# Column order of the wide float32r matmuls, and the SBUF placement of the pools behind the constants

A Trainium2 kernel in Tile, reviewed for correctness before it was run.

## The reference

~~~python
import math
import jax, jax.numpy as jnp
from jax import lax
import numpy as np
D_MODEL = 1024
BATCH = 1
SEQ = 512
DEPTH = 2
ATTN_HEADS_PER_GROUP = 8
ATTN_HEAD_DIM = 128
ATTN_WINDOWS = (128, 512, 2048)
ATTN_DILATIONS = (1, 4, 16)
N_ATTN_GROUPS = 3
ATTN_BLOCK = 128
ROPE_THETA = 500000.0
ROPE_DIM = ATTN_HEAD_DIM // 4
ATTN_QKV_WIDTH = N_ATTN_GROUPS * 3 * ATTN_HEADS_PER_GROUP * ATTN_HEAD_DIM
ATTN_OUT_WIDTH = ATTN_HEADS_PER_GROUP * ATTN_HEAD_DIM
SSM_EXPAND = 2
SSM_D_INNER = SSM_EXPAND * D_MODEL
SSM_HEAD_DIM = 64
SSM_HEADS = SSM_D_INNER // SSM_HEAD_DIM
SSM_STATE = 128
SSM_GROUPS = 8
SSM_CONV = 4
SSM_CHUNK = 128
SSM_CONV_DIM = SSM_D_INNER + 2 * SSM_GROUPS * SSM_STATE
SSM_IN_WIDTH = SSM_D_INNER + SSM_CONV_DIM + SSM_HEADS
D_FF = 2816
FFN_CONV = 3
NORM_EPS = 1e-5
kernel_name = "hybrid_dilated_attn_mamba2_convffn"
def rmsnorm(x, w):
    xf = x.astype(jnp.float32)
    y = xf * lax.rsqrt(jnp.mean(xf * xf, axis=-1, keepdims=True) + NORM_EPS)
    return (y * w.astype(jnp.float32)).astype(x.dtype)
def gated_group_rmsnorm(y, z, w, groups):
    g = y.astype(jnp.float32) * jax.nn.silu(z.astype(jnp.float32))
    shp = g.shape
    g = g.reshape(shp[:-1] + (groups, shp[-1] // groups))
    g = g * lax.rsqrt(jnp.mean(g * g, axis=-1, keepdims=True) + NORM_EPS)
    return g.reshape(shp) * w.astype(jnp.float32)
def causal_depthwise_conv(x, w, b):
    k = w.shape[0]
    y = lax.conv_general_dilated(
        x, w[:, None, :].astype(x.dtype), window_strides=(1,), padding=[(k - 1, 0)],
        dimension_numbers=("NWC", "WIO", "NWC"), feature_group_count=x.shape[-1])
    return y + b.astype(x.dtype)
def rope_tables(seq):
    pos = jnp.arange(seq, dtype=jnp.float32)
    inv_freq = ROPE_THETA ** (-jnp.arange(0, ROPE_DIM, 2, dtype=jnp.float32) / ROPE_DIM)
    ang = pos[:, None] * inv_freq[None, :]
    return jnp.cos(ang), jnp.sin(ang)
def apply_partial_rope(t, cos, sin):
    t = t.astype(jnp.float32)
    half = ROPE_DIM // 2
    c = cos[:, None, None, :]
    s = sin[:, None, None, :]
    x1 = t[..., :half]
    x2 = t[..., half:ROPE_DIM]
    return jnp.concatenate([x1 * c - x2 * s, x2 * c + x1 * s, t[..., ROPE_DIM:]], axis=-1)
def dilated_window_attention(q, k, v, dilation, steps):
    bsz, s, h, hd = q.shape
    length = s // dilation
    nb = -(-length // ATTN_BLOCK)
    lp = nb * ATTN_BLOCK
    def to_strided(t):
        t = t.reshape(bsz, length, dilation, h, hd).transpose(0, 2, 3, 1, 4)
        t = jnp.pad(t, ((0, 0), (0, 0), (0, 0), (0, lp - length), (0, 0)))
        return t.reshape(bsz, dilation, h, nb, ATTN_BLOCK, hd)
    def with_prev(t):
        prev = jnp.pad(t, ((0, 0), (0, 0), (0, 0), (1, 0), (0, 0), (0, 0)))[:, :, :, :-1]
        return jnp.concatenate([prev, t], axis=-2)
    qb = to_strided(q)
    kk = with_prev(to_strided(k))
    vv = with_prev(to_strided(v))
    scores = jnp.einsum("brhnqe,brhnke->brhnqk", qb, kk) * (hd ** -0.5)
    n_idx = jnp.arange(nb)[:, None, None]
    i_idx = jnp.arange(ATTN_BLOCK)[None, :, None]
    j_idx = jnp.arange(2 * ATTN_BLOCK)[None, None, :]
    delta = ATTN_BLOCK + i_idx - j_idx
    key_pos = (n_idx - 1) * ATTN_BLOCK + j_idx
    allowed = (delta >= 0) & (delta <= steps) & (key_pos >= 0)
    scores = jnp.where(allowed, scores, -jnp.inf)
    m = jnp.max(scores, axis=-1, keepdims=True)
    p = jnp.exp(scores - m)
    den = jnp.sum(p, axis=-1, keepdims=True)
    o = jnp.einsum("brhnqk,brhnke->brhnqe", p, vv) / den
    lse = (m + jnp.log(den))[..., 0]
    o = o.reshape(bsz, dilation, h, lp, hd)[:, :, :, :length]
    o = o.transpose(0, 3, 1, 2, 4).reshape(bsz, s, h, hd)
    lse = lse.reshape(bsz, dilation, h, lp)[:, :, :, :length]
    lse = lse.transpose(0, 3, 1, 2).reshape(bsz, s, h)
    return o, lse
def dilated_attention_mixer(h, w_qkv, w_o, cos, sin):
    bsz, s, _ = h.shape
    qkv = (h @ w_qkv).reshape(bsz, s, N_ATTN_GROUPS, 3, ATTN_HEADS_PER_GROUP, ATTN_HEAD_DIM)
    q = apply_partial_rope(qkv[:, :, :, 0], cos, sin)
    k = apply_partial_rope(qkv[:, :, :, 1], cos, sin)
    v = qkv[:, :, :, 2].astype(jnp.float32)
    outs, lses = [], []
    for g in range(N_ATTN_GROUPS):
        dil = ATTN_DILATIONS[g]
        o_g, lse_g = dilated_window_attention(q[:, :, g], k[:, :, g], v[:, :, g], dil,
                                              ATTN_WINDOWS[g] // dil)
        outs.append(o_g)
        lses.append(lse_g)
    wts = jax.nn.softmax(jnp.stack(lses, axis=2), axis=2)
    o = jnp.einsum("bsgh,bsghe->bshe", wts, jnp.stack(outs, axis=2))
    return o.reshape(bsz, s, ATTN_OUT_WIDTH).astype(h.dtype) @ w_o
def ssd_chunked_scan(x, dt, a, bm, cm):
    b, s, h, p = x.shape
    g, n = bm.shape[2], bm.shape[3]
    r = h // g
    c = s // SSM_CHUNK
    q = SSM_CHUNK
    x = x.reshape(b, c, q, g, r, p)
    dt = dt.reshape(b, c, q, g, r)
    bm = bm.reshape(b, c, q, g, n)
    cm = cm.reshape(b, c, q, g, n)
    a_dt = dt * a.reshape(g, r)
    a_cs = jnp.cumsum(a_dt, axis=2)
    xdt = x * dt[..., None]
    seg = a_cs[:, :, :, None] - a_cs[:, :, None, :]
    causal = jnp.tril(jnp.ones((q, q), dtype=bool))[:, :, None, None]
    lmat = jnp.exp(jnp.where(causal, seg, -jnp.inf))
    cb = jnp.einsum("bcign,bcjgn->bcijg", cm, bm)
    y_diag = jnp.einsum("bcijgr,bcjgrp->bcigrp", cb[..., None] * lmat, xdt)
    decay = jnp.exp(a_cs[:, :, -1:] - a_cs)
    states = jnp.einsum("bcjgn,bcjgr,bcjgrp->bcgrpn", bm, decay, xdt)
    chunk_decay = jnp.exp(a_cs[:, :, -1])
    def step(state, inp):
        st_c, dec_c = inp
        return state * dec_c[..., None, None] + st_c, state
    init = jnp.zeros((b, g, r, p, n), dtype=x.dtype)
    _, prev = lax.scan(step, init, (jnp.moveaxis(states, 1, 0), jnp.moveaxis(chunk_decay, 1, 0)))
    prev = jnp.moveaxis(prev, 0, 1)
    y_off = jnp.einsum("bcign,bcgrpn->bcigrp", cm, prev) * jnp.exp(a_cs)[..., None]
    return (y_diag + y_off).reshape(b, s, h, p)
def ssd_mixer(h, w_in, conv_w, conv_b, dt_bias, a_log, d_skip, norm_w, w_out):
    bsz, s, _ = h.shape
    gn = SSM_GROUPS * SSM_STATE
    zxbcdt = h @ w_in
    z = zxbcdt[..., :SSM_D_INNER]
    xbc = zxbcdt[..., SSM_D_INNER:SSM_D_INNER + SSM_CONV_DIM]
    dt_raw = zxbcdt[..., SSM_D_INNER + SSM_CONV_DIM:]
    xbc = jax.nn.silu(causal_depthwise_conv(xbc, conv_w, conv_b))
    xs = xbc[..., :SSM_D_INNER].reshape(bsz, s, SSM_HEADS, SSM_HEAD_DIM).astype(jnp.float32)
    bm = xbc[..., SSM_D_INNER:SSM_D_INNER + gn].reshape(bsz, s, SSM_GROUPS, SSM_STATE)
    cm = xbc[..., SSM_D_INNER + gn:].reshape(bsz, s, SSM_GROUPS, SSM_STATE)
    dt = jax.nn.softplus(dt_raw.astype(jnp.float32) + dt_bias.astype(jnp.float32))
    a = -jnp.exp(a_log.astype(jnp.float32))
    y = ssd_chunked_scan(xs, dt, a, bm.astype(jnp.float32), cm.astype(jnp.float32))
    y = y + d_skip.astype(jnp.float32)[:, None] * xs
    y = gated_group_rmsnorm(y.reshape(bsz, s, SSM_D_INNER), z, norm_w, SSM_GROUPS)
    return y.astype(h.dtype) @ w_out
def conv_ffn(h, w_up, conv_w, conv_b, w_down):
    u = causal_depthwise_conv(h @ w_up, conv_w, conv_b)
    gate, up = u[..., :D_FF], u[..., D_FF:]
    return (jax.nn.silu(gate) * up) @ w_down
def setup_inputs(seed: int = 0) -> dict:
    key = jax.random.key(seed)
    ks = jax.random.split(key, 20)
    n_attn = (DEPTH + 1) // 2
    n_ssm = DEPTH // 2
    f32 = jnp.float32
    def nrm(k, shape, scale):
        return jax.random.normal(k, shape, dtype=f32) * scale
    u = jax.random.uniform(ks[7], (n_ssm, SSM_HEADS), dtype=f32)
    dt0 = jnp.exp(u * (math.log(0.1) - math.log(0.001)) + math.log(0.001))
    dt0 = jnp.maximum(dt0, 1e-4)
    dt_bias = dt0 + jnp.log(-jnp.expm1(-dt0))
    a_log = jnp.log(jax.random.uniform(ks[8], (n_ssm, SSM_HEADS), dtype=f32, minval=1.0, maxval=16.0))
    return {
        "x": nrm(ks[0], (BATCH, SEQ, D_MODEL), 1.0),
        "mix_norm_w": 1.0 + nrm(ks[1], (DEPTH, D_MODEL), 0.02),
        "attn_w_qkv": nrm(ks[2], (n_attn, D_MODEL, ATTN_QKV_WIDTH), D_MODEL ** -0.5),
        "attn_w_o": nrm(ks[3], (n_attn, ATTN_OUT_WIDTH, D_MODEL), ATTN_OUT_WIDTH ** -0.5),
        "ssm_w_in": nrm(ks[4], (n_ssm, D_MODEL, SSM_IN_WIDTH), D_MODEL ** -0.5),
        "ssm_conv_w": nrm(ks[5], (n_ssm, SSM_CONV, SSM_CONV_DIM), SSM_CONV ** -0.5),
        "ssm_conv_b": nrm(ks[6], (n_ssm, SSM_CONV_DIM), 0.01),
        "ssm_dt_bias": dt_bias,
        "ssm_a_log": a_log,
        "ssm_d": 1.0 + nrm(ks[9], (n_ssm, SSM_HEADS), 0.1),
        "ssm_norm_w": 1.0 + nrm(ks[10], (n_ssm, SSM_D_INNER), 0.02),
        "ssm_w_out": nrm(ks[11], (n_ssm, SSM_D_INNER, D_MODEL), SSM_D_INNER ** -0.5),
        "ffn_norm_w": 1.0 + nrm(ks[12], (DEPTH, D_MODEL), 0.02),
        "ffn_w_up": nrm(ks[13], (DEPTH, D_MODEL, 2 * D_FF), D_MODEL ** -0.5),
        "ffn_conv_w": nrm(ks[14], (DEPTH, FFN_CONV, 2 * D_FF), FFN_CONV ** -0.5),
        "ffn_conv_b": nrm(ks[15], (DEPTH, 2 * D_FF), 0.01),
        "ffn_w_down": nrm(ks[16], (DEPTH, D_FF, D_MODEL), D_FF ** -0.5),
        "final_norm_w": 1.0 + nrm(ks[17], (D_MODEL,), 0.02),
    }
def reference(x, mix_norm_w, attn_w_qkv, attn_w_o, ssm_w_in, ssm_conv_w, ssm_conv_b,
              ssm_dt_bias, ssm_a_log, ssm_d, ssm_norm_w, ssm_w_out, ffn_norm_w, ffn_w_up,
              ffn_conv_w, ffn_conv_b, ffn_w_down, final_norm_w):
    cos, sin = rope_tables(x.shape[1])
    for i in range(DEPTH):
        h = rmsnorm(x, mix_norm_w[i])
        j = i // 2
        if i % 2 == 0:
            x = x + dilated_attention_mixer(h, attn_w_qkv[j], attn_w_o[j], cos, sin)
        else:
            x = x + ssd_mixer(h, ssm_w_in[j], ssm_conv_w[j], ssm_conv_b[j], ssm_dt_bias[j],
                              ssm_a_log[j], ssm_d[j], ssm_norm_w[j], ssm_w_out[j])
        h = rmsnorm(x, ffn_norm_w[i])
        x = x + conv_ffn(h, ffn_w_up[i], ffn_conv_w[i], ffn_conv_b[i], ffn_w_down[i])
    return rmsnorm(x, final_norm_w)
_drawn_inputs = setup_inputs
def setup_inputs(seed=0):
    import zlib
    import numpy as np
    out = dict(_drawn_inputs(seed))
    spreads = {}
    factors = {'ssm_conv_b': 5.482, 'ssm_norm_w': 4.131, 'ffn_conv_b': 5.106, 'final_norm_w': 2.876}
    for name, (base, spread) in spreads.items():
        noise = np.random.default_rng([zlib.crc32(name.encode()), seed]).standard_normal(out[name].shape)
        drawn = base * np.exp(spread * noise) if base else spread * noise
        out[name] = __import__('jax').numpy.asarray(drawn.astype(out[name].dtype))
    for name, factor in factors.items():
        out[name] = (out[name] * factor).astype(out[name].dtype)
    return out
~~~

## The kernel before

This version passed the check below.

~~~python
import math
from contextlib import ExitStack
import numpy as np
import concourse.bass as bass
import concourse.tile as tile
from concourse import mybir
from concourse._compat import with_exitstack
F32 = mybir.dt.float32
F32R = mybir.dt.float32r
AF = mybir.ActivationFunctionType
ALU = mybir.AluOpType
P = 128
S = 512
D = 1024
KD = D // P
DFF = 2816
NFF = DFF // P
NH = 8
NG = 3
DIL = 4
HD = 128
ROPE = 32
THETA = 500000.0
NSH = 32
NSG = 8
NCH = S // P
EPS = 1e-5
NEG = -1e30
FF_PARTS = ((0, 8), (8, 8), (16, 6))
C_MIX = 0
C_FFN = C_MIX + 2 * KD
C_FIN = C_FFN + 2 * KD
C_GN = C_FIN + KD
C_SCW = C_GN + 16
C_SCB = C_SCW + 32 * 4
C_FCW = C_SCB + 32
C_FCB = C_FCW + 2 * 44 * 3
C_DSK = C_FCB + 2 * 44
C_DTB = C_DSK + 16
C_ALG = C_DTB + NSH
C_END = C_ALG + NSH
SWAP = [(i + 16) % 32 for i in range(32)]
@with_exitstack
def trunk(ctx: ExitStack, tc: tile.TileContext, A, out):
    nc = tc.nc
    V, SC, G, T = nc.vector, nc.scalar, nc.gpsimd, nc.tensor
    dma = nc.sync.dma_start
    cp = ctx.enter_context(tc.tile_pool(name="cp", bufs=1))
    wr = ctx.enter_context(tc.tile_pool(name="wr", bufs=3))
    wh = ctx.enter_context(tc.tile_pool(name="wh", bufs=4))
    k2 = ctx.enter_context(tc.tile_pool(name="k2", bufs=2))
    sm = ctx.enter_context(tc.tile_pool(name="sm", bufs=4))
    ps = ctx.enter_context(tc.tile_pool(name="ps", bufs=3, space=bass.MemoryType.PSUM))
    att = tc.tile_pool(name="att", bufs=2)
    s3 = att.__enter__()
    def mm_bank(name):
        return ps.tile([P, 512], F32, tag="mm", name=name, bufs=3)
    def aux_bank(name):
        return ps.tile([P, 512], F32, tag="aux", name=name, bufs=3)
    def side_bank(name):
        return ps.tile([P, 512], F32, tag="side", name=name, bufs=2)
    def t2(name, tag, bufs, pool=k2, dtype=F32):
        return pool.tile([P, 512], dtype, tag=tag, name=name, bufs=bufs)
    def high_low(name):
        return t2(f"{name}h", "hl", 16, dtype=F32R), t2(f"{name}l", "hl", 16, dtype=F32R)
    par = cp.tile([P, C_END], F32, tag="par", name="par")
    ident = cp.tile([P, P], F32, tag="ident", name="ident")
    tri = cp.tile([P, P], F32, tag="tri", name="tri")
    ones = cp.tile([P, P], F32, tag="ones", name="ones")
    mhalf = cp.tile([P, 4], F32, tag="mhalf", name="mhalf")
    rcol = cp.tile([P, 4], F32, tag="rcol", name="rcol")
    xh = [cp.tile([P, S], F32R, tag=f"xh{k}", name=f"xh{k}") for k in range(KD)]
    xl = [cp.tile([P, S], F32R, tag=f"xl{k}", name=f"xl{k}") for k in range(KD)]
    rbc = cp.tile([P, S], F32, tag="rbc", name="rbc")
    dma(par[:, :C_FFN], A["par"][:, :C_FFN])
    V.memset(ones, 1.0)
    V.memset(mhalf, -0.5)
    SC.copy(rcol, mhalf)
    def col(c):
        return par[:, c : c + 1]
    def load_unit(src, name, n=1024, pieces=1, low=V):
        raw = wr.tile([P, 1024], F32, tag="raw", name=f"raw_{name}")
        hi = wh.tile([P, 1024], F32R, tag="hi", name=f"hi_{name}")
        lo = wh.tile([P, 1024], F32R, tag="lo", name=f"lo_{name}")
        for i in range(pieces):
            s = slice(i * n // pieces, (i + 1) * n // pieces)
            dma(raw[:, s], src[:, s])
            if pieces > 1:
                V.tensor_copy(hi[:, s], raw[:, s])
            else:
                SC.copy(hi[:, s], raw[:, s])
            low.tensor_tensor(lo[:, s], raw[:, s], hi.bitcast(F32)[:, s], op=ALU.subtract)
        return hi, lo
    def mm3(dst, hi, lo, at, rh, rl, first, last):
        w_h = hi[:, at * P : (at + 1) * P]
        w_l = lo[:, at * P : (at + 1) * P]
        T.matmul(dst, w_h, rh, start=first, stop=False)
        T.matmul(dst, w_h, rl, start=False, stop=False)
        T.matmul(dst, w_l, rh, start=False, stop=last)
    early = {}
    def project(src, name, low=V):
        if name in early:
            return early.pop(name)
        hi, lo = load_unit(src, name, low=low)
        t = mm_bank(name)
        for k in range(KD):
            mm3(t, hi, lo, k, xh[k], xl[k], k == 0, k == KD - 1)
        return t
    def norm_and_project(ssum, srcs):
        units = [(load_unit(src, name), mm_bank(name), name) for src, name in srcs]
        def part(i, ks):
            (hi, lo), t, _ = units[i]
            for k in ks:
                mm3(t, hi, lo, k, xh[k], xl[k], k == 0, k == KD - 1)
        with tc.manual_schedule(engines={mybir.EngineType.PE}):
            part(0, range(KD - 1))
            part(1, range(KD - 1))
            part(0, [KD - 1])
            part(1, [KD - 1])
            inv_rms(ssum, D, rcol)
            part(2, range(5))
            p = along_free(rcol, "rb")
            SC.copy(rbc, p)
            part(2, range(5, KD))
        for _, t, name in units:
            early[name] = t
    def prep(k, src, c_w, ssum):
        SC.activation(xh[k], src, AF.Copy, scale=col(c_w + k))
        V.scalar_tensor_tensor(
            xl[k], src, col(c_w + k), xh[k].bitcast(F32), op0=ALU.mult, op1=ALU.subtract
        )
        square(k, src, ssum)
    def square(k, src, ssum):
        if k == 0:
            SC.activation(ssum, src, AF.Square)
        else:
            sq = t2("sq", "sq", 2)[:, : src.shape[-1]]
            SC.activation(sq, src, AF.Square)
            G.tensor_tensor(ssum, ssum, sq, op=ALU.add)
    def inv_rms(ssum, n, r, more=None):
        p = aux_bank("ss")
        cn = r.shape[-1]
        for j in range(cn):
            js = slice(j * P, (j + 1) * P)
            T.matmul(p[:, j : j + 1], ssum[:, js], ones[:, 0:1], start=True, stop=more is None)
            if more is not None:
                T.matmul(p[:, j : j + 1], more[:, js], ones[:, 0:1], start=False, stop=True)
        ms = sm.tile([P, 4], F32, tag="ms", name="ms")
        V.tensor_scalar(ms[:, :cn], p[:, 0:cn], 1.0 / n, EPS, op0=ALU.mult, op1=ALU.add)
        G.tensor_tensor(r, ms[:, :cn], mhalf[:, :cn], op=ALU.pow)
    def along_free(r, name):
        p = aux_bank(name)
        for j in range(r.shape[-1]):
            T.matmul(
                p[:, j * P : (j + 1) * P], r[:, j : j + 1].to_broadcast([P, P]), ident,
                start=True, stop=True,
            )
        return p
    def down(n, load, ms, operand, kn, done, width=512, depth=1):
        held = []
        def finish():
            m, p, hi, lo, at = held.pop(0)
            mm3(p, hi, lo, at + kn - 1, *operand(kn - 1), kn == 1, True)
            done(m, p)
        for m in ms:
            hi, lo, at = load(m)
            p = mm_bank(f"{n}{m}")[:, :width]
            for c in range(kn - 1):
                mm3(p, hi, lo, at + c, *operand(c), c == 0, False)
            if len(held) == depth:
                finish()
            held.append((m, p, hi, lo, at))
        while held:
            finish()
    vt = {}
    def v_steps(g, half, pieces=1):
        state = {}
        n = f"v{g}{half}"
        def load(u):
            if u not in state:
                state[u] = load_unit(A["wv"][((g - 1) * 2 + half) * 4 + u], f"{n}{u}", pieces=pieces)
            return state[u]
        def step(u):
            if u == 0:
                state["p"] = [mm_bank(f"{n}{j}") for j in range(3)] + [aux_bank(f"{n}3")]
            hi, lo = load(u)
            for j in range(4):
                js = slice(j * P, (j + 1) * P)
                for b in range(2):
                    k = 2 * u + b
                    bs = slice(b * 512, (b + 1) * 512)
                    p = state["p"][j]
                    T.matmul(p, xh[k][:, js], hi[:, bs], start=k == 0, stop=False)
                    T.matmul(p, xl[k][:, js], hi[:, bs], start=False, stop=False)
                    T.matmul(p, xh[k][:, js], lo[:, bs], start=False, stop=k == KD - 1)
            if u == 3:
                tiles = []
                for j in range(4):
                    v = t2(f"{n}_{j}", "v", 12, s3)
                    SC.activation(v, state["p"][j], AF.Copy, scale=rcol[:, j : j + 1])
                    tiles.append(v)
                vt[g, half] = tiles
        return load, [lambda u=u: step(u) for u in range(4)]
    ssum = t2("ssum", "ssum", 2)
    load, first = v_steps(1, 0, 2)
    with tc.manual_schedule(engines={mybir.EngineType.SP}):
        for k in range(KD):
            xp = t2(f"xp{k}", "v", 12, s3)
            dma(xp, A["xp"][k])
            prep(k, xp, C_MIX, ssum)
            if k % 2 == 0:
                load(k // 2)
            elif k < 7:
                first[k // 2]()
        dma(ident, A["ident"])
        dma(par[:, C_FFN:], A["par"][:, C_FFN:])
    inv_rms(ssum, D, rcol)
    first[3]()
    rb = along_free(rcol, "rb")
    SC.copy(rbc, rb)
    cr = t2("cr", "cr", 1, s3)
    sr = t2("sr", "sr", 1, s3)
    dma(cr, A["ropec"])
    dma(sr[0:ROPE, :], A["ropes"])
    mask = s3.tile([P, 512], F32, tag="mask", name="mask", bufs=1)
    dma(mask, A["mask"])
    V.tensor_tensor(cr, cr, rbc, op=ALU.mult)
    V.tensor_tensor(sr[0:ROPE, :], sr[0:ROPE, :], rbc[0:ROPE, :], op=ALU.mult)
    dma(tri, A["tri"])
    for f in v_steps(2, 0)[1]:
        f()
    qk, v0 = {}, {}
    def in_blocks(ap):
        return ap.rearrange("p (n r l) -> p r n l", n=4, r=DIL)
    def by_residue(ap):
        return ap.rearrange("p (r n l) -> p r n l", n=4, r=DIL)
    def qk_step(h, g, c):
        n = f"qk{h}{g}{c}"
        p = project(A["wqk"][h * 7 + 2 * g + c], n)
        t = t2(n, "qk", 10, s3)
        at, of = (in_blocks, by_residue) if g == 0 else ((lambda ap: ap),) * 2
        V.tensor_tensor(at(t), of(p), of(cr), op=ALU.mult)
        rot = t2("rot" + n, "rot", 2, s3)
        R = slice(0, ROPE)
        V.stream_shuffle(rot[R, :], p[R, :], SWAP)
        G.tensor_tensor(rot[R, :], rot[R, :], sr[R, :], op=ALU.mult)
        G.tensor_tensor(at(t)[R], at(t)[R], of(rot)[R], op=ALU.add)
        qk[h, g, c] = t
    def v0_step(h):
        n = f"v0{h}"
        p = project(A["wqk"][h * 7 + 6], n)
        t = t2("t" + n, "vt", 1, s3)
        V.tensor_tensor(in_blocks(t), by_residue(p), by_residue(rbc), op=ALU.mult)
        pv = aux_bank("pv")
        for j in range(4):
            T.transpose(pv[:, j * P : (j + 1) * P], t[:, j * P : (j + 1) * P], ident)
        v0[h] = t2(n, "v0", 2, s3)
        SC.copy(v0[h], pv)
    def qk_steps(h):
        steps = [lambda g=g, c=c: qk_step(h, g, c) for g in range(NG) for c in range(2)]
        return steps + [lambda: v0_step(h)]
    scale = HD ** -0.5
    oh, ol = [], []
    def attend(h):
        q, kk = ([qk[h, g, c] for g in range(NG)] for c in range(2))
        half = h // 4
        es = slice(h % 4 * P, (h % 4 + 1) * P)
        prs, pts = {}, {}
        own = sm.tile([P, 3, 2, 4], F32, tag="own", name="own", bufs=2)
        oth = sm.tile([P, 2, 2, 4], F32, tag="oth", name="oth", bufs=2)
        neg = sm.tile([P, 2, 4], F32, tag="neg", name="neg", bufs=2)
        def scores(i0):
            for i in (i0, i0 + 1):
                sc = side_bank("sc")
                ii = slice(i * P, (i + 1) * P)
                k0 = P if i == 0 else 0
                T.matmul(sc[:, k0:256], q[0][:, ii], kk[0][:, i * P - P + k0 : (i + 1) * P], start=True, stop=True)
                T.matmul(sc[:, 256:384], q[1][:, ii], kk[1][:, ii], start=True, stop=True)
                T.matmul(sc[:, 384:512], q[2][:, ii], kk[2][:, ii], start=True, stop=True)
                pr = t2("pr", "pr", 7, s3)
                prs[i] = pr
                for w, cs in enumerate((slice(k0, 256), slice(256, 512))):
                    V.tensor_tensor_reduce(
                        out=pr[:, cs], in0=sc[:, cs], in1=mask[:, cs], scale=1.0, scalar=NEG * 2,
                        op0=ALU.add, op1=ALU.max, accum_out=own[:, w, 0, i : i + 1],
                    )
                V.tensor_scalar(neg[:, :, i], own[:, 0:2, 0, i], -scale, None, op0=ALU.mult)
                for w, cs in enumerate((slice(k0, 256), slice(256, 512))):
                    SC.activation(
                        pr[:, cs], pr[:, cs], AF.Exp, bias=neg[:, w, i : i + 1], scale=scale,
                        accum_out=own[:, w, 1, i : i + 1],
                    )
        def join():
            V.tensor_copy(own[:, 2], own[:, 0])
            for a in range(4):
                for b in range(4):
                    V.tensor_copy(oth[32 * b : 32 * b + 32, :, :, a], own[32 * a : 32 * a + 32, 1:3, :, b])
            w = sm.tile([P, 5, 2, 4], F32, tag="join", name="join", bufs=2)
            top, ex, f = w[:, 0], w[:, 1:3], w[:, 3]
            V.tensor_tensor(top, own[:, 0:2, 0], oth[:, :, 0], op=ALU.max)
            V.tensor_tensor(ex[:, 0], own[:, 0:2, 0], top, op=ALU.subtract)
            V.tensor_tensor(ex[:, 1], oth[:, :, 0], top, op=ALU.subtract)
            SC.activation(ex, ex, AF.Exp, scale=scale)
            V.tensor_tensor(f, own[:, 0:2, 1], ex[:, 0], op=ALU.mult)
            V.tensor_tensor(top, oth[:, :, 1], ex[:, 1], op=ALU.mult)
            V.tensor_tensor(f, f, top, op=ALU.add)
            V.reciprocal(f, f)
            V.tensor_tensor(w[:, 4], ex[:, 0], f, op=ALU.mult)
            return w[:, 4]
        def by_key(i):
            k0 = P if i == 0 else 0
            pr = prs[i]
            for w, cs in enumerate((slice(k0, 256), slice(256, 512))):
                V.tensor_scalar(pr[:, cs], pr[:, cs], share[:, w, i : i + 1], None, op0=ALU.mult)
            pp = aux_bank("pp")
            for b in range(k0 // P, 4):
                T.transpose(pp[:, b * P : (b + 1) * P], pr[:, b * P : (b + 1) * P], ident)
            pt = t2("pt", "pt", 4, s3)
            SC.copy(pt[:, k0:], pp[:, k0:])
            pts[i] = pt
        def values(i):
            ii = slice(i * P, (i + 1) * P)
            for b in range(max(i - 1, 0), i + 1):
                T.matmul(
                    po[:, ii], v0[h][:, b * P : (b + 1) * P], pts[i][:, (b - i + 1) * P : (b - i + 2) * P],
                    start=b == max(i - 1, 0), stop=b == i,
                )
            for g in (1, 2):
                T.matmul(
                    pg[:, ii], vt[g, half][i][:, es],
                    pts[i][:, (g + 1) * P : (g + 2) * P], start=g == 1, stop=g == 2,
                )
        scores(0)
        yield
        scores(2)
        yield
        share = join()
        yield
        by_key(0)
        by_key(1)
        yield
        po, pg = aux_bank(f"po{h}"), aux_bank(f"pg{h}")
        values(0)
        by_key(2)
        values(1)
        by_key(3)
        yield
        values(2)
        values(3)
        o = t2(f"o{h}", "o", 1, s3)
        SC.copy(in_blocks(o), by_residue(pg))
        V.tensor_tensor(o, o, po, op=ALU.add)
        o_h, o_l = high_low(f"o{h}")
        SC.copy(o_h, o)
        V.tensor_tensor(o_l, o, o_h.bitcast(F32), op=ALU.subtract)
        oh.append(o_h)
        ol.append(o_l)
    def weave(core, stages, fill):
        done = 0
        for i in range(stages):
            next(core, None)
            until = -(-len(fill) * (i + 1) // stages)
            for f in fill[done:until]:
                f()
            done = until
    wo_held = {}
    def wo_first(m):
        hi, lo = load_unit(A["wo"][m], f"wo{m}")
        p = mm_bank(f"wo{m}") if m < 3 else aux_bank(f"wo{m}")
        for h in range(NH - 1):
            mm3(p, hi, lo, h, oh[h], ol[h], h == 0, False)
        wo_held[m] = (hi, lo, p)
    for f in qk_steps(0):
        f()
    for h in range(NH):
        if h < NH - 1:
            fill = qk_steps(h + 1)
            if h == NH - 2:
                fill.pop()
        else:
            fill = qk_steps(h)[-1:] + [lambda m=m: wo_first(m) for m in range(4)]
        weave(attend(h), DIL + 2, fill)
        if h == 3:
            for f in v_steps(1, 1)[1] + v_steps(2, 1)[1]:
                f()
    att.__exit__(None, None, None)
    lp = ctx.enter_context(tc.tile_pool(name="lp", bufs=1, reuse_waits="tile"))
    xr = [lp.tile([P, S], F32, tag=f"xr{k}", name=f"xr{k}") for k in range(KD)]
    for k in range(KD):
        dma(xr[k], A["xt"][k])
    def natural(ap):
        return ap.rearrange("p (n l r) -> p n r l", n=4, r=DIL)
    ssum = t2("ssum1", "ssum", 2)
    for m in range(KD):
        if m not in wo_held:
            wo_first(m)
        hi, lo, p = wo_held[m]
        mm3(p, hi, lo, NH - 1, oh[-1], ol[-1], False, True)
        V.tensor_tensor(
            natural(xr[m]), natural(xr[m]), p.rearrange("p (n r l) -> p n r l", n=4, r=DIL),
            op=ALU.add
        )
        prep(m, xr[m], C_FFN, ssum)
    def conv(dst, src, c_w, c_b, taps):
        SC.activation(dst, src, AF.Identity, bias=col(c_b), scale=col(c_w + taps - 1))
        for j in range(1, taps):
            V.scalar_tensor_tensor(
                dst[:, j:], src[:, : S - j], col(c_w + taps - 1 - j), dst[:, j:],
                op0=ALU.mult, op1=ALU.add,
            )
    def ffn(layer, done):
        for part, (c0, cn) in enumerate(FF_PARTS):
            gh, gl = [], []
            for c in range(c0, c0 + cn):
                ab = []
                for gu in range(2):
                    i = 2 * c + gu
                    n = f"u{layer}_{i}"
                    p = project(A["wup"][layer * 44 + i], n)
                    us = t2("us" + n, "us", 3, lp)
                    V.tensor_tensor(us, p, rbc, op=ALU.mult)
                    a = t2("a" + n, "a", 13, lp)
                    conv(a, us, C_FCW + (layer * 44 + i) * 3, C_FCB + layer * 44 + i, 3)
                    ab.append(a)
                SC.activation(ab[0], ab[0], AF.Silu)
                G.tensor_tensor(ab[1], ab[0], ab[1], op=ALU.mult)
                g_h, g_l = high_low(f"g{c}")
                SC.copy(g_h, ab[1])
                G.tensor_tensor(g_l, ab[1], g_h.bitcast(F32), op=ALU.subtract)
                gh.append(g_h)
                gl.append(g_l)
            n = cn * P
            def load(m):
                i = (layer * len(FF_PARTS) + part) * KD + m
                return (*load_unit(A["wdn"][i][:, :n], f"wd{i}", n), 0)
            def add(m, p):
                V.tensor_tensor(xr[m], xr[m], p, op=ALU.add)
                if part == len(FF_PARTS) - 1:
                    done(m)
            if layer == 1 and part == len(FF_PARTS) - 1:
                finish(load, lambda c: (gh[c], gl[c]), cn)
                return
            down(f"wd{layer}{part}", load, range(KD), lambda c: (gh[c], gl[c]), cn, add)
    def up_first(layer):
        return [(A["wup"][layer * 44 + i], f"u{layer}_{i}") for i in range(3)]
    norm_and_project(ssum, up_first(0))
    ssum_a = t2("ssum2", "ssum", 2)
    ffn(0, lambda m: prep(m, xr[m], C_MIX + KD, ssum_a))
    norm_and_project(ssum_a, [(A["wdt"], "wdt"), (A["win"][0], "xs00"), (A["win"][2], "b0")])
    def b3(ap, n):
        return ap.unsqueeze(3).to_broadcast([ap.shape[0], ap.shape[1], ap.shape[2], n])
    c3 = lambda ap: ap.rearrange("p (c h) -> p c h", c=NCH)
    def cst(name):
        return lp.tile([P, P], F32, tag=name, name=name)
    dtt, adt, acs, dec, cdec = (cst(n) for n in ("dtt", "adt", "acs", "dec", "cdec"))
    rows = tc.dram_tile([NSH, S], F32, name="rows")
    dt3, dec3, cd3 = c3(dtt), c3(dec), c3(cdec)
    def decay_rates():
        p = project(A["wdt"], "wdt")
        draw = t2("draw", "us", 3, lp)
        V.tensor_tensor(draw[0:NSH, :], p[0:NSH, :], rbc[0:NSH, :], op=ALU.mult)
        pd = aux_bank("pd")
        for j in range(NCH):
            T.transpose(pd[:, j * NSH : (j + 1) * NSH], draw[0:NSH, j * P : (j + 1) * P], ident[0:NSH, 0:NSH])
        yield
        w = [t2("dtw", "tmp", 2, lp) for _ in range(2)]
        z, e, s1, sq1 = (w[0][:, i * P : (i + 1) * P] for i in range(4))
        po1, alg = (w[1][:, i * P : (i + 1) * P] for i in range(2))
        V.tensor_tensor(
            c3(z), c3(pd[:, 0:P]), par[:, C_DTB : C_DTB + NSH].unsqueeze(1).to_broadcast([P, NCH, NSH]),
            op=ALU.add,
        )
        V.scalar_tensor_tensor(e, z, -1.0, z, op0=ALU.mult, op1=ALU.max)
        SC.activation(e, e, AF.Exp, scale=-1.0)
        V.tensor_scalar(s1, e, 2.0, None, op0=ALU.add)
        V.reciprocal(s1, s1)
        V.tensor_tensor(s1, s1, e, op=ALU.mult)
        V.tensor_tensor(sq1, s1, s1, op=ALU.mult)
        V.tensor_scalar(po1, sq1, 1.0 / 17, None, op0=ALU.mult)
        for i in range(7, 0, -1):
            V.scalar_tensor_tensor(po1, po1, 1.0 / (2 * i + 1), sq1, op0=ALU.add, op1=ALU.mult)
        V.scalar_tensor_tensor(po1, po1, 1.0, s1, op0=ALU.add, op1=ALU.mult)
        V.tensor_scalar(z, z, 0.0, None, op0=ALU.max)
        V.scalar_tensor_tensor(dtt, po1, 2.0, z, op0=ALU.mult, op1=ALU.add)
        SC.activation(alg[:, 0:NSH], par[:, C_ALG : C_ALG + NSH], AF.Exp)
        V.scalar_tensor_tensor(
            c3(adt), c3(dtt), -1.0, alg[:, 0:NSH].unsqueeze(1).to_broadcast([P, NCH, NSH]),
            op0=ALU.mult, op1=ALU.mult,
        )
        yield
        pa = aux_bank("pa")
        T.matmul(pa[:, 0:P], tri, adt, start=True, stop=True)
        T.matmul(pa[:, P : 2 * P], ones, adt, start=True, stop=True)
        V.tensor_copy(acs, pa[:, 0:P])
        V.tensor_tensor(dec, pa[:, P : 2 * P], acs, op=ALU.subtract)
        SC.activation(dec, dec, AF.Exp)
        SC.activation(cdec, pa[:, P : 2 * P], AF.Exp)
        pr_ = aux_bank("prow")
        for c in range(NCH):
            T.matmul(pr_[0:NSH, c * P : (c + 1) * P], adt[:, c * NSH : (c + 1) * NSH], tri, start=True, stop=True)
        ar = t2("ar", "us", 3, lp)
        V.tensor_copy(ar[0:NSH, :], pr_[0:NSH, :])
        dma(rows, ar[0:NSH, :])
    def ssm_tile(i, c_conv, name):
        p = project(A["win"][i], name, V if c_conv is not None else G)
        us = t2("us" + name, *(("a", 13) if c_conv is None else ("us", 3)), lp)
        V.tensor_tensor(us, p, rbc, op=ALU.mult)
        if c_conv is None:
            SC.activation(us, us, AF.Silu)
            return us
        a = t2("a" + name, "a", 13, lp)
        conv(a, us, C_SCW + c_conv * 4, C_SCB + c_conv, 4)
        SC.activation(a, a, AF.Silu)
        return a
    def project_group(g, d):
        i = 6 * g
        return [
            lambda: d.update(x0=ssm_tile(i, 2 * g, f"xs{g}0")),
            lambda: d.update(b=ssm_tile(i + 2, 16 + g, f"b{g}")),
            lambda: d.update(c=ssm_tile(i + 3, 24 + g, f"c{g}")),
            lambda: d.update(x1=ssm_tile(i + 1, 2 * g + 1, f"xs{g}1")),
            lambda: d.update(z0=ssm_tile(i + 4, None, f"z{g}0")),
            lambda: d.update(z1=ssm_tile(i + 5, None, f"z{g}1")),
        ]
    two = lambda ap: ap.rearrange("p (h e) -> p h e", h=2)
    v4 = lambda ap, n=NCH: ap.rearrange("p (c h e) -> p c h e", c=n, h=2)
    def scan_group(g, d, ys):
        bt, ct, xs = d["b"], d["c"], (d["x0"], d["x1"])
        heads = [slice(4 * g + 2 * x, 4 * g + 2 * x + 2) for x in range(2)]
        xdt, xdd, prev, ee, lm = [], [], [], [], []
        def by_token(x):
            px = aux_bank("px")
            for c in range(NCH):
                T.transpose(px[:, c * P : (c + 1) * P], xs[x][:, c * P : (c + 1) * P], ident)
            t, u = t2("xdt", "xdt", 2, lp), t2("xdd", "tmp", 2, lp)
            V.tensor_tensor(v4(t), v4(px), b3(dt3[:, :, heads[x]], 64), op=ALU.mult)
            G.tensor_tensor(
                v4(u[:, 0:384], 3), v4(t[:, 0:384], 3), b3(dec3[:, 0:3, heads[x]], 64), op=ALU.mult
            )
            xdt.append(t)
            xdd.append(u)
        def states(x):
            pst = aux_bank("pst")
            for c in range(3):
                cs = slice(c * P, (c + 1) * P)
                T.matmul(pst[:, cs], btok[:, cs], xdd[x][:, cs], start=True, stop=True)
            t = t2("prev", "prev", 1, lp)
            SC.copy(t[:, 0:P], pst[:, 0:P])
            for c in range(1, 3):
                now, was = slice(c * P, (c + 1) * P), slice((c - 1) * P, c * P)
                V.tensor_tensor(
                    two(t[:, now]), two(t[:, was]),
                    cd3[:, c, heads[x]].unsqueeze(2).to_broadcast([P, 2, 64]), op=ALU.mult,
                )
                V.tensor_tensor(t[:, now], t[:, now], pst[:, now], op=ALU.add)
            prev.append(t)
        def decays(x):
            e_ = t2("ee", "ee", 2, lp)
            for hp in range(2):
                h = heads[x].start + hp
                t = t2("lm", "lm", 5, lp)
                dma(t, rows[h : h + 1, :].to_broadcast([P, S]))
                half = slice(hp * 64, (hp + 1) * 64)
                SC.activation(e_[half, P:512], t[half, P:512], AF.Exp)
                for c in range(NCH):
                    cs = slice(c * P, (c + 1) * P)
                    V.tensor_scalar(
                        t[:, cs], t[:, cs], acs[:, c * NSH + h : c * NSH + h + 1], 0.0,
                        op0=ALU.subtract, op1=ALU.min,
                    )
                SC.activation(t, t, AF.Exp)
                G.tensor_tensor(t, t, cb, op=ALU.mult)
                lm.append(t)
            ee.append(e_)
        def outputs(x):
            py, pf = side_bank("py"), side_bank("pf")
            for c in range(1, NCH):
                T.matmul(
                    pf[:, c * P : (c + 1) * P], prev[x][:, (c - 1) * P : c * P],
                    ct[:, c * P : (c + 1) * P], start=True, stop=True,
                )
            for hp in range(2):
                for c in range(NCH):
                    cs = slice(c * P, (c + 1) * P)
                    T.matmul(
                        py[hp * 64 : (hp + 1) * 64, cs],
                        xdt[x][:, c * P + hp * 64 : c * P + (hp + 1) * 64], lm[2 * x + hp][:, cs],
                        start=True, stop=True,
                    )
            yt = t2("yt", "yt", 2, lp)
            V.tensor_tensor(ee[x][:, P:512], ee[x][:, P:512], pf[:, P:512], op=ALU.mult)
            V.scalar_tensor_tensor(
                yt, xs[x], col(C_DSK + 2 * g + x), py, op0=ALU.mult, op1=ALU.add
            )
            V.tensor_tensor(yt[:, P:512], yt[:, P:512], ee[x][:, P:512], op=ALU.add)
            V.tensor_tensor(yt, yt, d[f"z{x}"], op=ALU.mult)
            sq = t2("gsq", "sq", 2)
            SC.activation(sq, yt, AF.Square)
            return yt, sq
        by_token(0)
        pb = aux_bank("pb")
        for c in range(3):
            T.transpose(pb[:, c * P : (c + 1) * P], bt[:, c * P : (c + 1) * P], ident)
        btok = t2("btok", "btok", 1, lp)
        SC.copy(btok[:, 0:384], pb[:, 0:384])
        pc = aux_bank("pc")
        for c in range(NCH):
            cs = slice(c * P, (c + 1) * P)
            T.matmul(pc[:, cs], bt[:, cs], ct[:, cs], start=True, stop=True)
        cb = t2("cb", "cb", 2, lp)
        V.tensor_tensor(
            cb.rearrange("p (c i) -> p c i", c=NCH), pc.rearrange("p (c i) -> p c i", c=NCH),
            tri.unsqueeze(1).to_broadcast([P, NCH, P]), op=ALU.mult,
        )
        yield
        decays(0)
        states(0)
        by_token(1)
        yield
        y0, sq0 = outputs(0)
        decays(1)
        states(1)
        yield
        y1, sq1 = outputs(1)
        V.tensor_tensor(sq0, sq0, sq1, op=ALU.add)
        yield
        rg = sm.tile([P, 4], F32, tag="rg", name="rg")
        inv_rms(sq0, 2 * P, rg)
        yield
        prg = along_free(rg, "prg")
        for x, y in enumerate((y0, y1)):
            V.scalar_tensor_tensor(y, y, col(C_GN + 2 * g + x), prg, op0=ALU.mult, op1=ALU.mult)
            y_h, y_l = high_low(f"y{g}{x}")
            SC.copy(y_h, y)
            V.tensor_tensor(y_l, y, y_h.bitcast(F32), op=ALU.subtract)
            ys.append((y_h, y_l))
    ssum_b = t2("ssum3", "ssum", 2)
    def write_groups(gs, ys):
        units = {}
        def step(m):
            i, at = divmod(m, 4)
            if i not in units:
                units[i] = [load_unit(A["wso"][2 * g + i], f"wso{g}{i}") for g in gs]
            p = mm_bank(f"wso{gs[0]}{m}")
            n = 2 * len(gs)
            for c in range(n):
                hi, lo = units[i][c // 2]
                mm3(p, hi, lo, at * 2 + c % 2, *ys[2 * gs[0] + c], c == 0, c == n - 1)
            V.tensor_tensor(xr[m], xr[m], p, op=ALU.add)
            if gs[-1] == NSG - 1:
                prep(m, xr[m], C_FFN + KD, ssum_b)
        return [lambda m=m: step(m) for m in range(KD)]
    ys = []
    tiles = [{} for _ in range(NSG)]
    ahead = [project_group(g, tiles[g]) for g in range(NSG)]
    weave(decay_rates(), 3, ahead[0])
    w01, w23, w4, w56 = (write_groups(gs, ys) for gs in ([0, 1], [2, 3], [4], [5, 6]))
    writes = [[], [], w01[:4], w01[4:], w23[:4], w23[4:], [], w4 + w56]
    for g in range(NSG):
        a, w = ahead[g + 1] if g < NSG - 1 else ahead[g][4:], writes[g]
        if g == NSG - 2:
            a = a[:4]
        if g == NSG - 1:
            fill = a + w
        else:
            n = -(-len(w) // len(a))
            fill = []
            for i, f in enumerate(a):
                fill += [f] + w[i * n : (i + 1) * n]
        weave(scan_group(g, tiles[g], ys), 6, fill)
    for f in write_groups([7], ys):
        f()
    norm_and_project(ssum_b, up_first(1))
    def finish(load, operand, cn):
        for hf in range(2):
            ts = slice(hf * 256, (hf + 1) * 256)
            ssum = t2(f"ssum4{hf}", "ssum", 2)[:, 0:256]
            last = {}
            def add(m, p):
                x = xr[m][:, ts]
                V.tensor_tensor(x, x, p, op=ALU.add)
                if m < KD - 1:
                    square(m, x, ssum)
                else:
                    last["sq"] = t2("sq", "sq", 2)[:, 0:256]
                    SC.activation(last["sq"], x, AF.Square)
                w = t2(f"xw{m}", "a", 13, lp)[:, 0:256]
                SC.activation(w, x, AF.Copy, scale=col(C_FIN + m))
                last[m] = w
            down(f"wz{hf}", load, range(KD), lambda c: [t[:, ts] for t in operand(c)], cn, add, 256, 2 - hf)
            rc = sm.tile([P, 2], F32, tag="rc", name="rc", bufs=2)
            inv_rms(ssum, D, rc, last["sq"])
            p = along_free(rc, "rb")[:, 0:256]
            SC.copy(rbc[:, ts], p)
            for k in range(0, KD, 2):
                ot = t2("ot", "hl", 16)
                for i in range(2):
                    o = ot[:, i * 256 : (i + 1) * 256]
                    if k + i in (1, 4, 7):
                        G.tensor_tensor(o, last[k + i], rbc[:, ts], op=ALU.mult)
                    else:
                        V.tensor_tensor(o, last[k + i], p, op=ALU.mult)
                dma(out[k : k + 2, :, ts].rearrange("k p t -> p k t"), ot.rearrange("p (k t) -> p k t", k=2))
    ffn(1, None)
def _constants():
    f = np.float32
    t = (np.arange(S).reshape(P, DIL).T).reshape(-1)
    half = ROPE // 2
    inv = (f(THETA) ** (-np.arange(0, ROPE, 2, dtype=f) / f(ROPE))).astype(f)
    ang = (t.astype(f)[:, None] * inv[None, :]).astype(f)
    c, s = np.cos(ang).T.astype(f), np.sin(ang).T.astype(f)
    ropec = np.ones((P, S), f)
    ropec[:half], ropec[half:ROPE] = c, c
    ropes = np.concatenate([-s, s], 0).astype(f)
    l = np.arange(P)
    here = l % 32 * DIL + l // 32
    mask = np.full((P, 512), NEG, f)
    for b in range(2):
        d = here[:, None] - (here[None, :] + (b - 1) * P)
        mask[:, b * P : (b + 1) * P][(d >= 0) & (d <= 128)] = 0
    d = l[:, None] - l[None, :]
    mask[:, 256:384][d >= 0] = 0
    mask[:, 384:512][(d >= 0) & (d % 4 == 0)] = 0
    tri = (l[:, None] <= l[None, :]).astype(f)
    return {
        "ropec": ropec, "ropes": ropes, "mask": mask, "ident": np.eye(P, dtype=f),
        "tri": tri,
    }
def _cols(a):
    return np.asarray(a).reshape(-1, P).T
def _layout(i):
    a = {k: np.asarray(v) for k, v in i.items()}
    f = np.float32
    xt = a["x"].reshape(S, D).T
    xp = xt.reshape(D, P, DIL).transpose(0, 2, 1).reshape(KD, P, S)
    w = {"xt": xt.reshape(KD, P, S), "xp": xp}
    qkv = a["attn_w_qkv"][0].reshape(KD, P, NG, 3, NH, HD)
    qk = qkv[:, :, :, :2].transpose(4, 2, 3, 1, 0, 5).reshape(NH, 6, P, D)
    v0 = qkv[:, :, 0, 2].transpose(2, 1, 0, 3).reshape(NH, 1, P, D)
    w["wqk"] = np.concatenate([qk, v0], 1).reshape(56, P, D)
    w["wv"] = (
        qkv[:, :, 1:, 2].reshape(4, 2, P, 2, 2, 512).transpose(3, 4, 0, 2, 1, 5).reshape(16, P, D)
    )
    w["wo"] = a["attn_w_o"][0].reshape(NH, P, KD, P).transpose(2, 1, 0, 3).reshape(KD, P, D)
    w["wup"] = (
        a["ffn_w_up"].reshape(2, KD, P, 2, NFF, P).transpose(0, 4, 3, 2, 1, 5).reshape(88, P, D)
    )
    dn = a["ffn_w_down"].reshape(2, NFF, P, KD, P)
    wdn = np.zeros((2, len(FF_PARTS), KD, P, 8, P), f)
    for part, (c0, cn) in enumerate(FF_PARTS):
        wdn[:, part, :, :, :cn] = dn[:, c0 : c0 + cn].transpose(0, 3, 2, 1, 4)
    w["wdn"] = wdn.reshape(-1, P, 1024)
    win = a["ssm_w_in"][0]
    tiles = win[:, : 48 * P].reshape(KD, P, 48, P).transpose(2, 1, 0, 3).reshape(48, P, D)
    order = []
    for g in range(NSG):
        order += [16 + 2 * g, 17 + 2 * g, 32 + g, 40 + g, 2 * g, 2 * g + 1]
    w["win"] = tiles[order]
    wdt = np.zeros((KD, P, P), f)
    wdt[:, :, :NSH] = win[:, 48 * P :].reshape(KD, P, NSH)
    w["wdt"] = wdt.transpose(1, 0, 2).reshape(P, D)
    w["wso"] = (
        a["ssm_w_out"][0].reshape(NSG, 2, P, 2, 4, P).transpose(0, 3, 2, 4, 1, 5).reshape(16, P, D)
    )
    par = np.zeros((P, C_END), f)
    par[:, C_MIX:C_FFN] = _cols(a["mix_norm_w"])
    par[:, C_FFN:C_FIN] = _cols(a["ffn_norm_w"])
    par[:, C_FIN:C_GN] = _cols(a["final_norm_w"])
    par[:, C_GN:C_SCW] = _cols(a["ssm_norm_w"])
    par[:, C_SCW:C_SCB] = a["ssm_conv_w"][0].reshape(4, 32, P).transpose(2, 1, 0).reshape(P, -1)
    par[:, C_SCB:C_FCW] = _cols(a["ssm_conv_b"])
    fo = lambda t: t.reshape(t.shape[:-1] + (2, NFF, P))
    par[:, C_FCW:C_FCB] = fo(a["ffn_conv_w"]).transpose(4, 0, 3, 2, 1).reshape(P, -1)
    par[:, C_FCB:C_DSK] = fo(a["ffn_conv_b"]).transpose(3, 0, 2, 1).reshape(P, -1)
    par[:, C_DSK:C_DTB] = _cols(np.repeat(a["ssm_d"][0], 64))
    par[:, C_DTB:C_ALG] = a["ssm_dt_bias"]
    par[:, C_ALG:C_END] = a["ssm_a_log"]
    w["par"] = par
    return w
def kernel(**inputs):
    import concourse.bacc as bacc
    from concourse.bass_utils import run_bass_kernel_spmd
    arrays = {**_layout(inputs), **_constants()}
    nc = bacc.Bacc("TRN2", target_bir_lowering=False, num_devices=1)
    feed, aps = {}, {}
    for name, a in arrays.items():
        a = np.ascontiguousarray(a)
        feed[f"in_{name}"] = a
        aps[name] = nc.dram_tensor(f"in_{name}", a.shape, mybir.dt.from_np(a.dtype), kind="ExternalInput").ap()
    out = nc.dram_tensor("out", (KD, P, S), F32, kind="ExternalOutput").ap()
    with tile.TileContext(nc, schedule_with_timeline_sim=True) as tc:
        trunk(tc, aps, out)
    r = run_bass_kernel_spmd(nc, [feed], core_ids=[0])
    return np.ascontiguousarray(np.asarray(r.results[0]["out"]).reshape(D, S).T).reshape(1, S, D)
~~~

## The change

The wide split-precision products, those in `mm3` and `v_steps`, now stream their moving operand and write PSUM through a permuted view. In four sweeps they visit every fourth group of four fp32 columns, instead of running straight across the bank. Operand and output use the same permutation, so each column of the result keeps its place and no reader changes. Two spacer tiles, `gap` and `gap2`, move the later pools by 192 and a further 64 bytes per partition, to place the operands better for the new order.

~~~diff
--- before.py
+++ after.py
@@ -71,8 +71,10 @@
     rcol = cp.tile([P, 4], F32, tag="rcol", name="rcol")
     xh = [cp.tile([P, S], F32R, tag=f"xh{k}", name=f"xh{k}") for k in range(KD)]
     xl = [cp.tile([P, S], F32R, tag=f"xl{k}", name=f"xl{k}") for k in range(KD)]
     rbc = cp.tile([P, S], F32, tag="rbc", name="rbc")
+    cp.tile([P, 48], F32, tag="gap", name="gap")
+    k2.tile([P, 16], F32, tag="gap2", name="gap2", bufs=1)
     dma(par[:, :C_FFN], A["par"][:, :C_FFN])
     V.memset(ones, 1.0)
     V.memset(mhalf, -0.5)
     SC.copy(rcol, mhalf)
@@ -90,14 +92,18 @@
             else:
                 SC.copy(hi[:, s], raw[:, s])
             low.tensor_tensor(lo[:, s], raw[:, s], hi.bitcast(F32)[:, s], op=ALU.subtract)
         return hi, lo
+    def in_turns(ap):
+        return ap.rearrange("p (a b f) -> p b a f", b=4, f=4)
+    def long_product(dst, w, x, first, last):
+        T.matmul(in_turns(dst), w, in_turns(x), start=first, stop=last)
     def mm3(dst, hi, lo, at, rh, rl, first, last):
         w_h = hi[:, at * P : (at + 1) * P]
         w_l = lo[:, at * P : (at + 1) * P]
-        T.matmul(dst, w_h, rh, start=first, stop=False)
-        T.matmul(dst, w_h, rl, start=False, stop=False)
-        T.matmul(dst, w_l, rh, start=False, stop=last)
+        long_product(dst, w_h, rh, first, False)
+        long_product(dst, w_h, rl, False, False)
+        long_product(dst, w_l, rh, False, last)
     early = {}
     def project(src, name, low=V):
         if name in early:
             return early.pop(name)
@@ -189,11 +195,11 @@
                 for b in range(2):
                     k = 2 * u + b
                     bs = slice(b * 512, (b + 1) * 512)
                     p = state["p"][j]
-                    T.matmul(p, xh[k][:, js], hi[:, bs], start=k == 0, stop=False)
-                    T.matmul(p, xl[k][:, js], hi[:, bs], start=False, stop=False)
-                    T.matmul(p, xh[k][:, js], lo[:, bs], start=False, stop=k == KD - 1)
+                    long_product(p, xh[k][:, js], hi[:, bs], k == 0, False)
+                    long_product(p, xl[k][:, js], hi[:, bs], False, False)
+                    long_product(p, xh[k][:, js], lo[:, bs], False, k == KD - 1)
             if u == 3:
                 tiles = []
                 for j in range(4):
                     v = t2(f"{n}_{j}", "v", 12, s3)
~~~

## The check

The check is the build for the chip, then a run in the instruction-level simulator with its race detector on. The run must end, and the outputs must be finite and agree with the reference within bounds. The ways it can end:

A. it passes
B. a data race: two accesses to the same memory (SBUF, PSUM or DRAM) that nothing orders, a PSUM bank conflict among them
C. a semaphore race: a wait that different increments can meet, or an increment or clear that is not ordered with a wait and can change what the wait sees
D. deadlock or hang: instructions wait on each other for ever, whether the build finds the cycle, the simulator stops, or the run times out
E. NaN or inf turns up in an output or on the way
F. wrong values: finite, but they differ from the reference by more than the check allows
G. a read of memory that was never written or still holds another tile's data, or an access out of bounds
H. the build refuses the kernel: no space, an operand or instruction that the hardware rules do not allow, or a check of the builder such as low-precision accumulation
I. the chip stops the program with an error

## The review, before the run

**SBUF space.** This is the tightest budget, counted per partition with each tile rounded up to 32 bytes.
- `cp` was 39,008: `par` 2,592, three 512-byte squares, `mhalf` and `rcol` 64 together, `xh`/`xl` 32,768, `rbc` 2,048. With `gap` it is 39,200.
- `wr` is 12,288 and `wh` 32,768.
- `k2` is 20 × 2,048 + 64 = 41,024, and `sm` is 1,024.
- `att` holds 42 tiles of 2,048 bytes, 86,016 in all.
- `lp` holds 41 such tiles plus five 512-byte constants, 86,528 in all.
- `att` is closed before `lp` opens, so the peak is 39,200 + 12,288 + 32,768 + 41,024 + 1,024 + 86,528 = 212,832.

The Trainium skill's SBUF page gives about 208 KiB usable after the descriptor scratch, which is 212,992 bytes. That leaves 160 bytes where 416 were free before. It fits unless the builder keeps more than 160 bytes for itself.

**Spacer tiles.** `gap` and `gap2` are never written or read. No instruction waits for them, no slot is contended and no NaN can come from them. Both carry an explicit `name`, so the missing assignment target does not matter. The remaining doubt is a builder that dislikes a tile without accessors. Nothing in the code or the rules points to one.

**The permutation.** `"p (a b f) -> p b a f"` with b=4 and f=4 gives free dims [4, 32, 4] with steps [4, 16, 1] at width 512. At width 256, used by `finish`, it gives [4, 16, 4].
- The largest offset is 3·4 + 31·16 + 3 = 511, or 255 at the narrow width. Every column is named exactly once.
- `in_turns` is applied to both `dst` and `x`. Moving column n therefore lands in output column n.
- Both widths divide by 16. All callers pass 512 columns or the `[:, ts]` slices of 256.
- The stationary operand `w` is untouched.

**Legality.** Dim 0 is still the partition. There are three free dims, as in the already accepted `V.tensor_tensor(at(t), of(p), of(cr), ...)`. TensorE is a different instruction, so this is a small remaining doubt. Innermost runs are four unit-step fp32 elements, which is even and 16 bytes long, so no float32r evenness or alignment rule looks threatened. The output stays inside one 2 KiB bank. `rearrange` on tiles and on slices is already used elsewhere.

**PSUM accumulation.** The first matmul of each group has `start=True`; later ones accumulate. The Trainium skill's PSUM page says that a first matmul clears the bits of the whole bank over the quadrants it writes, and that a strided output sets bits only on the columns it addresses. Here all columns of the group are addressed, by the same view each time. Every product of a group goes through `long_product`, so no group mixes two views. Each `mm` or `aux` bank used this way holds one group. In the 256-wide case columns 256–511 are neither written nor read.

**Ordering and slots.** The readers (`V.tensor_tensor(us, p, rbc, ...)`, `done(m, p)`, the `AF.Copy` in `v_steps`) still take whole tiles after the last matmul. Tile orders them from the tracked accesses, and the bounding ranges are unchanged. Bank counts stay at 3 + 3 + 2 = 8. `held`, `early` and `wo_held` keep the same number of live banks. There are no hand-written semaphores to recount. A different matmul cost could move other work in the schedule, but first writes within a tag keep code order.

**Piecewise loads.** With `pieces=2`, unit u's slices `bs` coincide with the two 512-column pieces. The permuted view of `hi[:, bs]` stays inside its piece.

**Numerics.** Each output column receives the same products in the same k order. The high/low split is unchanged, so values should match the earlier version.

**Least trusted place:** the 160 bytes left by `gap` and `gap2`, then the builder's acceptance of a three-dim moving and output pattern on a float32r matmul.

Chances: A 83%, B 1%, C 1%, D 2%, E 1%, F 2%, G 1%, H 8%, I 1%.

Forecast: A.

## The result

The version passed the check. It also gave the right result on a Trainium2 chip.

## Which parts matter

Each of these was run through the same check:

- the change without its part at lines 97 to 99 (from `T.matmul(dst, w_h, rh, start=first, stop=False)`) of the kernel before: passed the check
- the change without its part at lines 193 to 195 (from `T.matmul(p, xh[k][:, js], hi[:, bs], start=k == 0, stop=False)`) of the kernel before: passed the check

## Why

**One view on both sides.** The result stands on `T.matmul(in_turns(dst), w, in_turns(x), start=first, stop=last)`. A matmul turns each streamed column of `x` into one output column. The same permutation on both sides therefore returns moving column n to output column n.

The view `"p (a b f) -> p b a f"` with b=4 and f=4 has free sizes [4, 32, 4] and steps [4, 16, 1] at width 512. The highest offset is 3·4 + 31·16 + 3 = 511. At width 256 the sizes are [4, 16, 4] and the highest offset is 255. Each column is named exactly once, so `V.tensor_tensor(us, p, rbc, op=ALU.mult)` and the other readers need no change.

Permuting only `dst` or only `x` would have put finite values in the wrong columns (not run). A width that is not a multiple of 16 could not be split by this pattern (not run). The callers pass 512, or 256 through `down(f"wz{hf}", ...)` in `finish`.

**Accumulation.** `long_product(dst, w_h, rh, first, False)` opens a group and the later products add to it. The opening product addresses all columns of its group, so every later one finds its column already started. Each bank used this way holds one group.

The two groups of call sites also stand alone. With the three lines of `mm3` left as before, the version passed. With the three lines of `v_steps` left as before, it passed. The kernel before, with all six straight, passed too. No site relies on the other using the new order.

**Order between engines.** The change adds no hand-written semaphore and no PSUM bank, and its two new tags, `gap` and `gap2`, belong to tiles that nothing writes or reads. Tile still orders each bank's reader after its last product and each product after the writes of `xh`, `xl`, `hi` and `lo`. In the loads with `pieces=2`, `hi[:, bs]` is exactly one 512-column piece, and the permuted view stays inside it. The check's race detector found nothing.

**Space.** By the count in the review, the peak with `lp` open is 212,832 bytes per partition, against about 208 KiB. If both are reserved, the spacers take 192 and 64 bytes of the at most 416 that were free and leave at most 160. On that count a `gap` of 96 floats instead of 48 would add 192 bytes and overrun (not run). The builder accepted the real sizes. Nothing writes or reads the spacers, so they add no wait and no unwritten read.

**Operand form.** A float32r matmul with three free dims in both the moving operand and the PSUM output was the one form without a precedent in the kernel before. The pass shows that the build and the simulator accept it. Each ablated version kept it at one of the two groups of sites and passed.

**Not settled.** No run leaves out the spacers alone, so it is not shown whether the builder reserves bytes for a tile that is never written, or whether the placement has any effect. The exact space limit of the builder is not printed. No timing is shown, so whether the new order gains speed is open.

## On a chip

The values are settled further than by the simulator alone, since the version gave the right result on a Trainium2 chip. Speed stays open: the Trainium skill's PSUM page says that non-contiguous PSUM access slows matmuls, and no time is shown for these views with runs of four fp32 columns.

## The review in hindsight

The forecast was right. The deciding step was "`in_turns` is applied to both `dst` and `x`. Moving column n therefore lands in output column n", together with the offset sum that reaches 511 and no further. The byte count that left at most 160 bytes was the other step that mattered, because it turned the largest doubt about the build into a number.

One statement was less complete than the code. "The readers [...] still take whole tiles" names three readers and leaves out others that do not: `V.stream_shuffle(rot[R, :], p[R, :], SWAP)` and `V.tensor_tensor(draw[0:NSH, :], p[0:NSH, :], rbc[0:NSH, :], op=ALU.mult)` read some partitions only. They still read all columns, so the conclusion stands.

The step "so no group mixes two views" was right, but the sums do not depend on it. Accumulation goes column by column, and a straight product and a permuted product over the same columns would add up alike (not run).

## What to carry to other kernels

When a matmul's column order is changed, check that the moving operand and the output carry the same permutation, and that the view names every column of the group once at each width that callers pass. Check that the opening product of each group addresses all the columns that later products add to, since the written bits follow the columns addressed. When padding tiles come along, recount the bytes per partition at the moment when the open pools together take the most bytes.
